# A change to a kernel

A Trainium2 kernel in raw Bass for eight cores. Each change is traced through the code before it is run; then its result is given, and at the end why.

## The inputs

From the reference program:

~~~python
D_MODEL = 1024
BATCH = 8
SEQ = 4096
DEPTH = 1
N_META = 16
BLOCK = 128
WINDOW = 128
HEAD_DIM = 64
A_HEADS = D_MODEL // 256
A_V_DIM = 2 * HEAD_DIM
A_WIDTH = A_HEADS * A_V_DIM
B_HEADS = D_MODEL // 128
B_KV_HEADS = max(1, B_HEADS // 4)
B_GROUP = B_HEADS // B_KV_HEADS
B_WIDTH = B_HEADS * HEAD_DIM
D_FF = -(-8 * D_MODEL // (3 * 256)) * 256
EPS = 1e-6
QA_W = A_HEADS * 2 * HEAD_DIM
KA_W = A_HEADS * 2 * HEAD_DIM
VA_W = A_WIDTH
QB_W = B_WIDTH
KB_W = B_KV_HEADS * HEAD_DIM
VB_W = B_KV_HEADS * HEAD_DIM
GATE_W = D_MODEL
PROJ_W = QA_W + KA_W + VA_W + QB_W + KB_W + VB_W + 2 * GATE_W
def setup_inputs(seed: int = 0) -> dict:
    key = jax.random.key(seed)
    ks = jax.random.split(key, 20)
    def w(k, shape, fan_in):
        return jax.random.normal(k, shape, jnp.float32) * (fan_in ** -0.5)
    def gain(k, shape):
        return 1.0 + 0.02 * jax.random.normal(k, shape, jnp.float32)
    return {
        "x": jax.random.normal(ks[0], (BATCH, SEQ, D_MODEL), jnp.float32),
        "meta_tokens": jax.random.normal(ks[1], (N_META, D_MODEL), jnp.float32),
        "norm_mix": gain(ks[2], (DEPTH, D_MODEL)),
        "w_in": w(ks[3], (DEPTH, D_MODEL, PROJ_W), D_MODEL),
        "lambda_q1": 0.1 * jax.random.normal(ks[4], (DEPTH, HEAD_DIM), jnp.float32),
        "lambda_k1": 0.1 * jax.random.normal(ks[5], (DEPTH, HEAD_DIM), jnp.float32),
        "lambda_q2": 0.1 * jax.random.normal(ks[6], (DEPTH, HEAD_DIM), jnp.float32),
        "lambda_k2": 0.1 * jax.random.normal(ks[7], (DEPTH, HEAD_DIM), jnp.float32),
        "subln_gain": gain(ks[8], (DEPTH, A_V_DIM)),
        "sink_logits": 0.5 * jax.random.normal(ks[9], (DEPTH, B_HEADS), jnp.float32),
        "w_branch_a": w(ks[10], (DEPTH, A_WIDTH, D_MODEL), A_WIDTH),
        "w_branch_b": w(ks[11], (DEPTH, B_WIDTH, D_MODEL), B_WIDTH),
        "w_out": w(ks[12], (DEPTH, D_MODEL, D_MODEL), D_MODEL),
        "norm_ffn": gain(ks[13], (DEPTH, D_MODEL)),
        "w_ff_gate": w(ks[14], (DEPTH, D_MODEL, D_FF), D_MODEL),
        "w_ff_up": w(ks[15], (DEPTH, D_MODEL, D_FF), D_MODEL),
        "w_ff_down": w(ks[16], (DEPTH, D_FF, D_MODEL), D_FF),
        "norm_final": gain(ks[17], (D_MODEL,)),
    }
~~~

## The kernel

This version passes the check below. Parts that the changes do not touch are left out, as marked.

~~~python
import numpy as np
import ml_dtypes
import concourse.bass as bass
import concourse.mybir as mybir
from concourse.bass_utils import run_bass_kernel_spmd
F32 = mybir.dt.float32
BF16 = mybir.dt.bfloat16
AF = mybir.ActivationFunctionType
ALU = mybir.AluOpType
AX = mybir.AxisListType
D = 1024
SEQ = 4096
NMETA = 16
L = SEQ + NMETA
DFF = 2816
PROJ_W = 4352
# ... lines 17 to 19 left out
SLOPE_B = [2.0 ** (-1.0 * (i + 1)) for i in range(8)]
NEG = -8.0 * 30000.0 * 16.0
# ... lines 22 to 28 stand in the diff
        self.nc = nc
        self.off = base
        self.limit = limit
        self.n = 0
    def alloc(self, name, shape, dt):
        nbytes = int(np.prod(shape[1:])) * (2 if dt == BF16 else 4)
        o = (self.off + 63) // 64 * 64
        assert o + nbytes <= self.limit, (name, o, nbytes, self.limit)
        self.off = o + nbytes
        self.n += 1
        return self.nc.alloc_sbuf_tensor_at(f"{name}_{self.n}", list(shape), dt, offset=o)
# ... lines 40 to 47 left out
        for qb in range(4):
# ... lines 49 to 63 left out
def first_order():
    jobs, order = [], []
    def job(kind, t, i, on):
        jobs.append(dict(j=len(jobs), kind=kind, t=t, i=i, on=on))
        order.append(("job", jobs[-1]))
    for kb in range(5):
        order.append(("turn", kb))
    for t in range(8):
# ... lines 72 to 75 left out
        job("KB", t, 0, "v")
        for i in range(4):
            job("V", t, i, "v")
# ... lines 79 to 90 stand in the diff
            job("KBm", t, 0, "a")
            job("Vm", t, 0, "v")
            job("VBm", t, 0, "v")
# ... lines 94 to 98 left out
def attention_items():
    tiles = []
    n = grp = nbias = 0
    for T in range(8):
        items = []
        for hi, h in enumerate(HEADS):
# ... lines 105 to 109 left out
            for gi, (gname, blocks) in enumerate(groups):
                for bi, blk in enumerate(blocks):
                    items.append(dict(br="A", n=n, T=T, h=h, kv=T * 4 + hi, gname=gname, blk=blk, first=(bi == 0),
                                      last=(bi == len(blocks) - 1), first_group=(gi == 0),
# ... lines 114 to 119 left out
        for i in range(4 * T, 4 * T + 4):
            kinds = [(-1, -1)] + ([(0, i - 1)] if i > 0 else []) + [(1, i)] + ([(2, i + 1)] if i < 31 else [])
            for ti, (ty, j) in enumerate(kinds):
                items.append(dict(br="B", n=n, T=T, i=i, ty=ty, blk=j, first=(ti == 0), last=(ti == len(kinds) - 1),
                                  grp=grp, rows=16 if ty < 0 else 128, bias=False, nb=nbias, head_start=False,
                                  tile_start=False))
# ... lines 126 to 130 left out
def kv_range(T, h):
    slope = SLOPE_A[h]
    blocks = ([j for j in range(0, 4 * T) if slope * (128.0 * (4 * T - j - 1) + 1.0) < THR] + list(range(4 * T, 4 * T + 4))
              + [j for j in range(4 * T + 4, 32) if slope * (128.0 * (j - 4 * T - 4) + 1.0) < THR])
# ... lines 135 to 149 stand in the diff
            for part in range(2):
                yield "W", T, blk, half, part
# ... lines 152 to 156 left out
        for sel in range(2):
            for part in range(2):
                yield "gu", T, f, sel, part
    for half in range(2):
        for blk in range(4):
            for k in range(6):
                yield "dn", T, half, blk, k
def ring_job(step):
# ... lines 165 to 170 stand in the diff
        return step[:4], step[4] == 0, step[4] == 1
    if k == "dn":
        return step[:4], step[4] == 0, step[4] == 5
# ... lines 174 to 176 left out
class Order:
    def __init__(self, tiles):
        self.tiles = tiles
        self.steps = []
        self.at = dict(pe=0.0, act=0.0, dve=0.0, pool=0.0)
        self.ready = {("q", 0): 20.0}
        self.bank = [0.0, 0.0]
        self.jobs = 0
        self.of = {}
        self.later = []
        self.done = set()
    def run(self, engine, need, cost):
        t = max([self.at[engine]] + [self.ready.get(n, 0.0) for n in need]) + cost
        self.at[engine] = t
        return t
    def claim(self, name):
        self.of[name] = self.jobs % 2
        self.jobs += 1
    def emit(self, st):
        self.steps.append(st)
        self.done.add(st if st[0] not in "sv" else (st[0], st[1]["n"]))
        k, rd = st[0], self.ready
# ... lines 199 to 220 left out
        elif k == "fin":
            T, h, kk = st[1:]
# ... lines 223 to 233 left out
        else:
            name, first, last = ring_job(st)
# ... lines 236 to 243 left out
            if k == "dn" and st[4] == 5:
                cost = 0.434
# ... lines 246 to 265 stand in the diff
                if half == 1:
                    self.later.append(("sq", T, blk))
# ... lines 268 to 272 left out
            elif k == "gu":
                T, f = st[1:3]
                self.bank[self.of["gu", T, f, 0]] = self.run("dve", [("tg", T, f)], 0.69) + 0.1
                self.bank[b] = rd["hid", T] = self.run("dve", ["job"], 0.69) + 0.1
            elif k == "dn":
                T, half, blk = st[1:4]
# ... lines 279 to 287 stand in the diff
            T, blk = st[1:]
            rd["sqa"] = self.run("act", [("W", T, blk)], 1.25) + 0.1
            rd["rs", T, blk] = self.run("pool", ["sqa"], 1.7) + 0.1
# ... lines 291 to 299 left out
        elif k == "fo":
            T, blk = st[1:]
            t = self.run("dve", [("fo", T, blk)], 1.3) + 0.1
            rd["lx", T + 1, blk] = t + 5.0
            if T < 7:
                self.later.append(("lx", T + 1, blk))
# ... lines 306 to 323 stand in the diff
            return [("hs", st[1], st[2])]
        if k == "gu" and st[2:] == (0, 0, 0):
            return [("mT", st[1])]
# ... lines 327 to 329 left out
    def may(self, st):
        k, done = st[0], self.done
        if k == "v":
            it = st[1]
            if it["br"] == "A" and it["last"] and it["first_group"]:
                return not any(x[0] == "fin" and x[3] < 2 for x in self.later)
            if it["br"] == "B" and it["last"] and it["i"] >= 2:
# ... lines 337 to 344 stand in the diff
            return hn == 0 or ("yt", (hn - 1) // 4, HEADS[(hn - 1) % 4]) in done
        elif k in ("yt", "bt"):
# ... lines 347 to 363 left out
    def when(self, st):
        k, rd = st[0], self.ready
        if k == "s":
            it = st[1]
            need = [("half", it["n"] - 1)] + ([("q", it["T"])] if it["tile_start"] else [])
# ... lines 369 to 377 left out
        elif k in ("rs", "fo", "lx"):
            need = [st]
        else:
            name, first, last = ring_job(st)
# ... lines 382 to 386 left out
    def build(self):
        att = []
        items = [it for tile in self.tiles for it in tile]
        for it in items:
# ... lines 391 to 396 left out
        for k, it in att:
# ... lines 398 to 400 left out
        for i, (k, it) in enumerate(att):
# ... lines 402 to 404 left out
        part = []
        for T in range(-1, 8):
# ... lines 407 to 459 left out
def ring_tables(steps):
    jobs = {}
    for st in steps:
        name, first, last = ring_job(st)
# ... lines 464 to 466 left out
    for st in steps:
        name, first, last = ring_job(st)
# ... lines 469 to 484 left out
def build_nc():
    nc = bass.Bass("TRN2", target_bir_lowering=False)
    def din(name, shape, dt=F32):
        return nc.dram_tensor(name, list(shape), dt, kind="ExternalInput").ap()
    x = din("x", [SEQ, D])
    meta = din("meta_tokens", [NMETA, D])
    w_in = din("w_in", [D, PROJ_W])
    w_ba = din("w_branch_a", [512, D])
    w_bb = din("w_branch_b", [512, D])
    w_out = din("w_out", [D, D])
    w_g = din("w_ff_gate", [D, DFF])
    w_u = din("w_ff_up", [D, DFF])
    w_d = din("w_ff_down", [DFF, D])
# ... lines 498 to 507 left out
    out = nc.dram_tensor("out", [SEQ, D], F32, kind="ExternalOutput").ap()
    w_scr = nc.dram_tensor("w_scr", [UNITS, 128, 2048], BF16, kind="Internal").ap()
    k_scr = nc.dram_tensor("k_scr", [4, 128, 4096], BF16, kind="Internal").ap()
# ... lines 511 to 517 stand in the diff
        return PS3[:, i, :]
    def bankb(i):
        return PSF.ap()[:, i * 512:(i + 1) * 512].bitcast(BF16)
    A = Arena(nc, SBUF_LO, SBUF_HI)
# ... lines 522 to 554 left out
    ybb = [A.alloc("ybb", [128, 512], BF16) for _ in range(2)]
    area_g = A.off + 2112
    A1 = Arena(nc, area_a, area_g)
# ... lines 558 to 595 stand in the diff
    accv = acc[:].rearrange("p (q s) c -> p q s c", s=2)
    def sem(name):
        return nc.alloc_semaphore(name)
    d_id, d_const, v_lam, a_lam, v_chain, p_ones = sem("d_id"), sem("d_const"), sem("v_lam"), sem("a_lam"), sem("v_chain"), sem("p_ones")
    d_xt = [sem(f"d_xt{i}") for i in range(4)]
    a_sq, p_rs, v_xs, t_tr, v_zh = sem("a_sq"), sem("p_rs"), sem("v_xs"), sem("t_tr"), sem("v_zh")
# ... lines 602 to 617 stand in the diff
    tiles = attention_items()
# ... lines 619 to 625 stand in the diff
    def oreg(s, qb):
        ri = qb * 2 + s
        return 3 + ri // 3, (ri % 3) * 129, ri
    def sbank(n, half):
        return (2 * n + half) % 3
    def rbank(name):
# ... lines 632 to 657 stand in the diff
            return [unit(st[1], "W", st[3], 0), unit(st[1], "W", st[3], 1)]
        if st[0] == "gu" and st[2] % 2 == 1 and st[4] == 1:
            return [unit(st[1], "gu", st[2], st[3])]
# ... lines 661 to 663 left out
    def program_tensor(pe):
        pe.wait_ge(d_id, 32)
        seen = set()
        for what, arg in order1:
            if what == "turn":
# ... lines 669 to 672 left out
                if kb >= 2:
                    pe.wait_ge(v_zh, kb - 1)
# ... lines 675 to 701 left out
            for c in range(8):
# ... lines 703 to 726 left out
                elif kind == "Q":
                    ins = pe.matmul(bank(b), lhsT=Wq[:, c, i * 128:(i + 1) * 128], rhs=Zt[t][:, c, :],
                                    start=(c == 0), stop=(c == 7))
                else:
# ... lines 731 to 737 stand in the diff
                on, count = ring_no[j - 2]["free"]
                if on == "a":
                    pe.wait_ge(a_free, count)
                else:
                    pe.wait_ge(v_free, count)
        def weights(u):
            pe.wait_ge(d_w[u % NW], 16 * (u // NW + 1))
            return Wr[u % NW]
        for st in steps:
# ... lines 747 to 755 left out
                if it["tile_start"]:
# ... lines 757 to 779 left out
            elif k == "v":
# ... lines 781 to 799 left out
                ins.then_inc(t_pv, 1)
            elif k == "yt":
# ... lines 802 to 807 left out
                ins.then_inc(t_job, 1)
            elif k == "bt":
                T, i = st[1:]
                claim(st)
                pe.wait_ge(v_g, [it["grp"] for it in tiles[T] if it["br"] == "B" and it["i"] == i][0] + 1)
                for cc in range(4):
# ... lines 814 to 827 stand in the diff
                T, f, br = st[1:]
                claim(st)
                w = weights(unit(T, "Y", f, br))
                if f == 0 and br == 0:
                    pe.wait_ge(v_free, max([freed(("yt", T, h)) for h in HEADS] +
# ... lines 833 to 836 left out
                ins.then_inc(t_job, 1)
            elif k == "W":
                T, blk, half, part = st[1:]
# ... lines 840 to 842 left out
                if blk == 0 and half == 0 and part == 0:
                    pe.wait_ge(p_m, 8 * (T + 1))
# ... lines 845 to 858 left out
            elif k == "gu":
                T, f, sel, part = st[1:]
# ... lines 861 to 871 left out
            elif k == "dn":
                T, half, blk, kk = st[1:]
# ... lines 874 to 876 left out
                nf = 4 if kk < 5 else 2
# ... lines 878 to 888 left out
    def program_scalar(act):
# ... lines 890 to 898 left out
        for what, arg in order1:
# ... lines 900 to 910 left out
                continue
# ... lines 912 to 923 stand in the diff
                               func=AF.Copy).then_inc(a_first, 1)
# ... lines 925 to 928 left out
        for st in steps:
            k = st[0]
            if k == "s":
                it = st[1]
                n, rows, T, blk = it["n"], it["rows"], it["T"], it["blk"]
                if n >= 2:
                    act.wait_ge(t_pv, n - 1)
                for half in range(2):
                    if it["bias"]:
                        act.wait_ge(v_b, 2 * it["nb"] + half + 1)
                    elif half == 0:
                        act.wait_ge(t_s, n + 1)
                    if it["br"] == "A" and it["gname"] != "diag":
                        h = it["h"]
                        col = h * 32 + (4 * T - blk) if it["gname"] == "below" else 128 + h * 32 + (blk - 4 * T - 4)
                        act.activation(out=Pt[n % 2][:, half, :], in_=PS3[:, sbank(n, half), :], func=AF.Exp, scale=0.125,
                                       bias=cst[:, col:col + 1]).then_inc(a_p, 1)
                    else:
# ... lines 947 to 959 stand in the diff
                act.wait_ge(v_free, freed(("W", T, blk, 1)))
# ... lines 961 to 967 left out
            elif k == "gu" and st[3] == 0 and st[4] == 1:
                T, f = st[1:3]
                act.wait_ge(t_job, ring[st[:4]]["j"] + 1)
                if T * 22 + f >= 2:
                    pT, pf = divmod(T * 22 + f - 2, 22)
                    act.wait_ge(v_free, freed(("gu", pT, pf, 1)))
                act.activation(out=tg[f % 2][:, :], in_=bank(rbank(st[:4])), func=AF.Tanh, scale=0.5).then_inc(a_tg, 1)
# ... lines 975 to 983 left out
    def program_vector(ve):
# ... lines 985 to 1046 left out
        for st in steps:
            k = st[0]
            if k == "s" and st[1]["bias"]:
                it = st[1]
                ve.wait_ge(t_s, it["n"] + 1)
                for s in range(2):
                    sb = PS3[:, sbank(it["n"], s), :]
                    off = 384 - 128 * (it["blk"] - 4 * it["T"])
# ... lines 1055 to 1101 left out
            elif k == "fin":
                T, h, kk = st[1:]
# ... lines 1104 to 1112 left out
                elif kk == 3:
                    ve.wait_ge(p_sq, hn + 1)
                    ve.tensor_reduce(out=ss4[:, 0, :], in_=t4[:, :, :], axis=AX.X, op=ALU.add).then_inc(v_ss, 1)
                elif kk == 4:
                    ve.wait_ge(p_ss, hn + 1)
                    if hn > 0:
                        ve.wait_ge(t_job, ring["yt", (hn - 1) // 4, HEADS[(hn - 1) % 4]]["j"] + 1)
                    for qb in range(4):
# ... lines 1121 to 1126 stand in the diff
                if T > 0:
                    ve.wait_ge(t_job, ring["Y", T - 1, 7, 1]["j"] + 1)
                ve.tensor_copy(out=yT[:, h, :], in_=bankb(rbank(st))[:, 0:512]).then_inc(v_free, 1)
            elif k == "bt":
                T, i = st[1:]
                ve.wait_ge(t_job, ring[st]["j"] + 1)
                ve.tensor_copy(out=yT[:, 4:8, (i % 4) * 128:(i % 4 + 1) * 128],
# ... lines 1134 to 1144 stand in the diff
                ve.wait_ge(t_job, ring[st[:4]]["j"] + 1)
                ve.wait_ge(d_x[blk], 16 * (T + 1))
                ve.scalar_tensor_tensor(out=h1[:, blk, half * 512:(half + 1) * 512], in0=bank(rbank(st[:4])), scalar=0.5,
                                        in1=h1[:, blk, half * 512:(half + 1) * 512], op0=ALU.mult, op1=ALU.add).then_inc(v_free, 1)
            elif k == "rs":
# ... lines 1150 to 1152 left out
                if m >= 2:
                    ve.wait_ge(t_job, ring["tr", (m - 2) // 4, (m - 2) % 4]["j"] + 1)
                ve.tensor_scalar(out=hsb[blk % 2][:, :], in0=h1[:, blk, :], scalar1=stt[:, blk, 2:3], scalar2=None,
                                 op0=ALU.mult).then_inc(v_hs, 1)
            elif k == "tr":
                T, blk = st[1:]
                pv = bankb(rbank(st)).rearrange("p (c t) -> p c t", t=128)
                ve.wait_ge(t_job, ring[st]["j"] + 1)
                ve.tensor_tensor(out=mT[:, :, blk * 128:(blk + 1) * 128], in0=pv[:, :, :],
                                 in1=gffn[:, :].unsqueeze(2).broadcast_to([128, 8, 128]), op=ALU.mult).then_inc(v_free, 1)
# ... lines 1163 to 1171 left out
            elif k == "dn" and st[4] == 5:
                T, half, blk = st[1:4]
# ... lines 1174 to 1181 left out
    def program_gpsimd(po):
# ... lines 1183 to 1192 left out
        po.dma_start(out=Wk[:], in_=w_in[:, 512:1024].rearrange("(c p) n -> p c n", p=128)).then_inc(d_wk, 16)
        def load_weights(k):
            if k == 0:
                po.dma_start(out=Wkvb[:], in_=w_in[:, 2048:2304].rearrange("(c p) n -> p c n", p=128)).then_inc(d_wkvb, 16)
            elif k == 1:
                po.dma_start(out=Wv[:], in_=w_in[:, 1024:1536].rearrange("(c p) n -> p c n", p=128)).then_inc(d_wv, 16)
            elif k == 2:
                po.dma_start(out=Wq[:], in_=w_in[:, 0:512].rearrange("(c p) n -> p c n", p=128)).then_inc(d_wq, 16)
            else:
                for g in range(2):
                    for r in range(4):
# ... lines 1204 to 1235 stand in the diff
            po.wait_ge(a_sq, kb + 1)
# ... lines 1237 to 1247 stand in the diff
            T, h = kv // 4, HEADS[kv % 4]
            b0, b1 = kv_range(T, h)
# ... lines 1250 to 1252 left out
        po.wait_ge(a_first, count1["a"])
        po.wait_ge(v_first, count1["v"])
# ... lines 1255 to 1281 stand in the diff
                if hn > 0:
                    po.wait_ge(v_y, hn)
# ... lines 1284 to 1288 left out
            elif k == "fin" and st[3] == 2:
# ... lines 1290 to 1292 left out
                po.tensor_tensor(out=yv4[:, :, :], in0=yv4[:, :, :], in1=t4[:, :, :], op=ALU.add).then_inc(p_chain, 1)
# ... lines 1294 to 1304 left out
            elif k == "fsq":
# ... lines 1306 to 1320 stand in the diff
                sp.wait_ge(v_xs, kb - 3)
            sp.dma_start(out=xt[kb % 4][:, :], in_=x[(kb - 1) * 128:kb * 128, :]).then_inc(d_xt[kb % 4], 16)
        sp.dma_start(out=xt[0][:16, :], in_=meta).then_inc(d_xt[0], 16)
        load_block(1)
        sp.dma_start(out=ident[:], in_=ident_d).then_inc(d_id, 16)
        load_block(2)
        sp.dma_start(out=gmix[:], in_=n_mix.rearrange("(c p) -> p c", p=128), allow_slow_non_contiguous=True).then_inc(d_id, 16)
# ... lines 1328 to 1337 left out
        for what, arg in order1:
# ... lines 1339 to 1346 left out
            if kind == "K" and i == 3:
# ... lines 1348 to 1353 stand in the diff
                sp.wait_ge(a_first, jb["done"])
                sp.dma_start(out=qa_scr[t], in_=qst[0][:]).then_inc(d_qst[0], 16)
            elif kind == "QB" and i == 3:
                sp.wait_ge(a_first, jb["done"])
                sp.dma_start(out=qb_scr[t], in_=qst[1][:]).then_inc(d_qst[1], 16)
        sp.wait_ge(t_first, NJ1)
        sp.wait_ge(a_first, count1["a"])
        sp.wait_ge(v_first, count1["v"])
# ... lines 1362 to 1420 stand in the diff
                load_x(T, blk)
            elif k == "fo":
                T, blk = st[1:]
# ... lines 1424 to 1433 stand in the diff
                        nu += 1
                        sp.wait_ge(t_u, nu)
                    else:
                        sp.wait_ge(t_job, ring[ring_job(st)[0]]["j"] + 1)
                    load_unit(u + NW)
        for blk in range(4):
            sp.wait_ge(d_out[blk], 16 * 8)
# ... lines 1441 to 1466 left out
~~~

## The check

Each version is built for the chip and then run in the instruction-level simulator with its race detector on. The run must end, and the outputs must be finite and agree with the reference within bounds. A version can fail by a data race, a semaphore race, a deadlock, NaN or inf, wrong values, a read of memory that it has not written, or a refusal by the build. The simulator fills memory that was never written with NaN and refuses most reads of bytes that still belong to an earlier tile. The race detector takes semaphore waits and drains, with what follows from them, as order. Queue order serves between TensorE's matmuls and transposes, except in the row-tile case below; on another engine it does not order a compute instruction's write after an earlier compute instruction's read, whatever the distance. It also counts as data races, when nothing orders them, two engines on one PSUM bank and 32-partition quadrant, reads included; two matmuls from different row tiles of one tiling mode into one bank and quadrant; and two Pool instructions in which different Q7 cores both read or both write the same 16 partitions, the cores being counted from each operand's start partition. A wait on an engine's compute instruction covers its earlier compute instructions. Most reads of SBUF or PSUM bytes last written under another tensor's name are refused, padding included.

## Change 1, to the kernel above

~~~diff
--- before.py
+++ after.py
@@ -22,7 +22,8 @@
 THR = 60.0
 HEADS = (3, 2, 1, 0)
 NW = 9
-UNITS = 42
+UNITS = 50
+NSG = 5
 SBUF_LO, SBUF_HI = 16512, 229344
 class Arena:
     def __init__(self, nc, base, limit):
@@ -79,12 +80,14 @@
             job("VB", t, i, "a")
             if i in (1, 3) and t < 7:
                 order.append(("turn", 6 + 4 * t + i // 2))
-        for h in range(4):
-            job("Q", t, h, "a")
+        if t == 0:
+            for h in range(4):
+                job("Q", t, h, "a")
         if t < 7:
             order.append(("turn", 8 + 4 * t))
-        for r in range(4):
-            job("QB", t, r, "a")
+        if t == 0:
+            for r in range(4):
+                job("QB", t, r, "a")
         if t == 0:
             for h in range(4):
                 job("Km", t, h, "a")
@@ -135,15 +138,21 @@
     return min(blocks), max(blocks) + 1
 def fill_steps(T):
     if T < 0:
-        for t in range(8):
-            for f in range(8):
-                for br in range(2):
-                    for part in range(2):
-                        yield "G", t, f, br, part
-        yield ("gates_done",)
+        for t in range(1, 8):
+            for i in range(8):
+                for part in range(2):
+                    yield "Q", t, i, part
         return
+    ahead = NSG - 1
+    for f in range(ahead):
+        for br in range(2):
+            for part in range(2):
+                yield "G", T, f, br, part
     for f in range(8):
         for br in range(2):
+            if f + ahead < 8:
+                for part in range(2):
+                    yield "G", T, f + ahead, br, part
             yield "Y", T, f, br
     for blk in range(4):
         for half in range(2):
@@ -165,6 +174,8 @@
     k = step[0]
     if k == "G":
         return step[:4], step[4] == 0, step[4] == 1
+    if k == "Q":
+        return step[:3], step[3] == 0, step[3] == 1
     if k == "W":
         return step[:4], step[4] == 0, step[4] == 1
     if k == "gu":
@@ -246,20 +257,20 @@
             rd["job"] = self.run("pe", ["bank"] + self.needs(st), cost) + 0.15
             if not last:
                 return
-            if k == "G":
-                if st[1:4] == (0, 7, 1):
-                    rd["q", 1] = rd["job"] + 25.0
-                self.bank[b] = self.run("act", ["job"], 0.6) + 0.1
+            if k == "Q":
+                self.bank[b] = self.run("dve", ["job"], 0.69) + 0.1
+                if st[2] == 7:
+                    rd["q", st[1]] = self.bank[b] + 15.0
+            elif k == "G":
+                self.bank[b] = rd["gt", st[1:4]] = self.run("act", ["job"], 0.6) + 0.1
             elif k in ("yt", "bt"):
                 self.bank[b] = self.run("dve", ["job"], 0.45) + 0.1
             elif k == "Y":
                 T, f, br = st[1:]
-                self.bank[b] = self.run("dve", ["job"], 0.69) + 0.1
+                self.bank[b] = self.run("dve", ["job", ("gt", st[1:])], 0.69) + 0.1
                 if br == 1:
                     rd["m"] = self.bank[b]
                     rd["m", T] = rd["m"] = self.run("pool", ["m"], 1.3) + 0.1
-                    if f == 0:
-                        rd["sg", T, 7] = rd["m"] + 8.0
             elif k == "W":
                 T, blk, half = st[1:4]
                 self.bank[b] = rd["W", T, blk] = self.run("dve", ["job"], 0.69) + 0.1
@@ -279,9 +290,6 @@
                 self.bank[b] = rd["dn", T, blk] = self.run("dve", ["job"], 0.69) + 0.1
                 if half == 1:
                     self.later.append(("fsq", T, blk))
-                    if blk == 3:
-                        for f in range(2, 7):
-                            rd["sg", T + 1, f] = rd["job"] + 3.0 + 3.0 * (f - 1)
     def other(self, st):
         k, rd = st[0], self.ready
         if k == "sq":
@@ -306,18 +314,12 @@
         elif k == "lx":
             T, blk = st[1:]
             rd["x", T, blk] = rd["lx", T, blk] + 6.0
-        elif k == "gates_done":
-            t = max(self.at.values())
-            for f in range(2, 7):
-                rd["sg", 0, f] = t + 4.0 + 3.0 * f
     def needs(self, st):
         k = st[0]
         if k == "yt":
             return [("yt", st[1], st[2])]
         if k == "bt":
             return [("bt", st[2])]
-        if k == "Y":
-            return [("sg", st[1], st[2])]
         if k == "W":
             return [("m", st[1]), ("x", st[1], st[2])]
         if k == "tr":
@@ -337,8 +339,8 @@
                 return ("bt", (it["i"] - 2) // 4, it["i"] - 2) in done
         elif k == "s":
             it = st[1]
-            if it["tile_start"] and it["T"] == 1:
-                return ("G", 0, 7, 1, 1) in done
+            if it["tile_start"] and it["T"] >= 1:
+                return ("Q", it["T"], 7, 1) in done
         elif k == "fin" and st[3] == 4:
             T, h = st[1:3]
             hn = T * 4 + HEADS.index(h)
@@ -511,7 +513,7 @@
     v_scr = nc.dram_tensor("v_scr", [4, 128, 32, 129], BF16, kind="Internal").ap()
     qa_scr = nc.dram_tensor("qa_scr", [8, 128, 4, 512], BF16, kind="Internal").ap()
     qb_scr = nc.dram_tensor("qb_scr", [8, 128, 4, 512], BF16, kind="Internal").ap()
-    g_scr = nc.dram_tensor("g_scr", [64, 128, 2, 512], F32, kind="Internal").ap()
+    z_scr = nc.dram_tensor("z_scr", [8, 128, 4096], BF16, kind="Internal").ap()
     PSF = nc.alloc_psum_tensor("psf", [128, 8 * 512], F32)
     PS3 = PSF.ap().rearrange("p (b n) -> p b n", n=512)
     def bank(i):
@@ -558,38 +560,41 @@
     A1.n = 100
     Wk = A1.alloc("Wk", [128, 8, 512], BF16)
     Wv = A1.alloc("Wv", [128, 8, 512], BF16)
-    Wq = A1.alloc("Wq", [128, 8, 512], BF16)
-    Wqb = A1.alloc("Wqb", [128, 8, 512], BF16)
     Wkvb = A1.alloc("Wkvb", [128, 8, 256], BF16)
     xt = [A1.alloc("xt", [128, D], F32) for _ in range(4)]
     xs = [A1.alloc("xs", [128, D], BF16) for _ in range(2)]
-    qst = [A1.alloc("qst", [128, 4, 512], BF16) for _ in range(2)]
     kst = A1.alloc("kst", [128, 4, 512], BF16)
     vst = A1.alloc("vst", [128, 4, 4, 129], BF16)
     lamt = A1.alloc("lamt", [128, 4, 64], F32)
     lamj = A1.alloc("lamj", [128, 2, 64], F32)
-    G = Arena(nc, area_g, SBUF_HI)
-    G.n = 200
-    Zt = [G.alloc("Zt", [128, 8, 512], BF16) for _ in range(8)]
-    Wg = G.alloc("Wg", [128, 8, 2048], BF16)
-    gst = [G.alloc("gst", [128, 512], F32) for _ in range(4)]
-    B = Arena(nc, area_g, SBUF_HI)
+    B = Arena(nc, area_g + 8192, SBUF_HI)
     B.n = 300
     QT1 = B.alloc("qt1", [128, 4, 512], BF16)
     QTb1 = B.alloc("qtb1", [128, 4, 512], BF16)
-    sgD = [B.alloc("sgG", [128, 2, 512], F32) for _ in range(2)]
-    Wr = [B.alloc("Wr", [128, 2048], BF16) for _ in range(4)]
+    Wr14 = [B.alloc("Wr", [128, 2048], BF16) for _ in range(4)]
     h1 = B.alloc("h1", [128, 4, D], F32)
     mT = B.alloc("mT", [128, 8, 512], BF16)
     hsb = [B.alloc("hsb", [128, D], BF16) for _ in range(2)]
     tg = [B.alloc("tg", [128, 512], F32) for _ in range(2)]
     hid_at = B.off
     hidT = B.alloc("hidT", [128, 22, 512], BF16)
-    Wr += [B.alloc("Wr", [128, 2048], BF16) for _ in range(NW - 4)]
+    Wr0 = B.alloc("Wr", [128, 2048], BF16)
+    qst_at = B.off
+    Wr58 = [B.alloc("Wr", [128, 2048], BF16) for _ in range(NW - 5)]
+    Wr = [Wr0] + Wr14 + Wr58
+    G = Arena(nc, area_g, qst_at)
+    G.n = 200
+    Zt = [G.alloc("Zt", [128, 8, 512], BF16) for _ in range(8)]
+    assert G.off <= hid_at
+    G.off = hid_at
+    Wq = G.alloc("Wq", [128, 8, 512], BF16)
+    Wqb = G.alloc("Wqb", [128, 8, 512], BF16)
+    Q = Arena(nc, qst_at, SBUF_HI)
+    Q.n = 500
+    qst = [Q.alloc("qst", [128, 4, 512], BF16) for _ in range(4)]
     H = Arena(nc, hid_at, B.off)
     H.n = 400
-    sgH = [H.alloc("sgG", [128, 2, 512], F32) for _ in range(5)]
-    sgG = sgD + sgH
+    sgG = [H.alloc("sgG", [128, 2, 512], F32) for _ in range(NSG)]
     QT = [QT0, QT1]
     QTb = [QTb0, QTb1]
     neglam = lams[:, 4:5]
@@ -602,16 +607,16 @@
     p_half, p_chain = sem("p_half"), sem("p_chain")
     v_rr, p_acc, p_sq = sem("v_rr"), sem("p_acc"), sem("p_sq")
     v_ss, p_ss, p_rs2, p_rsf = sem("v_ss"), sem("p_ss"), sem("p_rs2"), sem("p_rsf")
-    d_wk, d_wkvb, d_wv, d_wq, d_wqb, d_wg = sem("d_wk"), sem("d_wkvb"), sem("d_wv"), sem("d_wq"), sem("d_wqb"), sem("d_wg")
+    d_wk, d_wkvb, d_wv, d_wq, d_wqb = sem("d_wk"), sem("d_wkvb"), sem("d_wv"), sem("d_wq"), sem("d_wqb")
     t_first, a_first, v_first = sem("t_first"), sem("a_first"), sem("v_first")
-    d_kst, d_vst, d_qst, d_scr = sem("d_kst"), sem("d_vst"), [sem("d_qst0"), sem("d_qst1")], [sem(f"d_scr{i}") for i in range(4)]
+    d_kst, d_vst, d_zst, d_z = sem("d_kst"), sem("d_vst"), sem("d_zst"), sem("d_z")
+    d_qst, d_scr = [sem(f"d_qst{i}") for i in range(4)], [sem(f"d_scr{i}") for i in range((UNITS + 5) // 6)]
     d_tab, d_q, d_kv = sem("d_tab"), [sem("d_q0"), sem("d_q1")], [sem("d_kv0"), sem("d_kv1")]
     t_s, v_b, a_p, t_pv, v_g = sem("t_s"), sem("v_b"), sem("a_p"), sem("t_pv"), sem("v_g")
     v_y = sem("v_y")
     t_job, a_free, v_free = sem("t_job"), sem("a_free"), sem("v_free")
-    d_gst = [sem(f"d_gst{i}") for i in range(4)]
     d_w, t_u = [sem(f"d_w{i}") for i in range(NW)], sem("t_u")
-    d_sg, d_x, d_out = [sem(f"d_sg{i}") for i in range(7)], [sem(f"d_x{i}") for i in range(4)], [sem(f"d_out{i}") for i in range(4)]
+    d_x, d_out = [sem(f"d_x{i}") for i in range(4)], [sem(f"d_out{i}") for i in range(4)]
     p_m, a_sq2, v_hs, a_tg, a_sqf, v_o = sem("p_m"), sem("a_sq2"), sem("v_hs"), sem("a_tg"), sem("a_sqf"), sem("v_o")
     jobs1, order1, count1 = first_order()
     NJ1 = len(jobs1)
@@ -619,7 +624,6 @@
     steps = Order(tiles).build()
     ring, ring_no = ring_tables(steps)
     NCONST = 9
-    GLAST = ring["G", 7, 7, 1]["j"]
     first_b = min(it["grp"] for it in tiles[0] if it["br"] == "B")
     def block_rows(kb):
         return 16 if kb == 0 else 128
@@ -632,26 +636,41 @@
         return 6 + ring[name]["j"] % 2
     def freed(name):
         return ring[name]["free"][1]
-    def gate_slot(T, f):
-        if f in (0, 7):
-            return 0, 2 * T + (1 if f == 0 else 2)
-        return f, T + 1
     def unit(T, kind, *a):
+        if kind == "G":
+            pair, br = a
+            return T * UNITS + (0, 2, 4, 8)[pair] + br * (1, 1, 2, 1)[pair]
         if kind == "Y":
             f, br = a
-            return T * UNITS + (f // 4) * 2 + br
+            return T * UNITS + (5 + 2 * br if f < 4 else 10 + br)
         if kind == "W":
             half, part = a
-            return T * UNITS + 4 + half * 2 + part
+            return T * UNITS + 12 + half * 2 + part
         if kind == "gu":
             f, sel = a
-            return T * UNITS + 8 + f // 2 * 2 + sel
+            return T * UNITS + 16 + f // 2 * 2 + sel
         half, k = a
-        return T * UNITS + 30 + half * 6 + k
-    def scr_group(u):
-        return 0 if u < 8 else 1 if u < 18 else 2 if u < 30 else 3
-    SCR_ALL = (8, 10, 12, 12)
+        return T * UNITS + 38 + half * 6 + k
+    source = {}
+    for i in range(8):
+        source[unit(0, "G", i // 2, i % 2)] = ("G", i // 2, i % 2)
+        if i < 4:
+            source[unit(0, "Y", i // 2 * 4, i % 2)] = ("Y", i // 2, i % 2)
+            source[unit(0, "W", i // 2, i % 2)] = ("W", i // 2, i % 2)
+    for i in range(22):
+        source[unit(0, "gu", i // 2 * 2, i % 2)] = ("gu", i // 2, i % 2)
+    for i in range(12):
+        source[unit(0, "dn", i // 6, i % 6)] = ("dn", i // 6, i % 6)
+    assert len(source) == UNITS
+    def load_q_at(T):
+        at = [i for i, st in enumerate(steps) if st == ("Q", T, 7, 1)]
+        if T >= 2:
+            at += [i for i, st in enumerate(steps) if st[0] == "v" and st[1]["T"] == T - 2 and st[1]["br"] == "B"]
+        return max(at)
+    q_at = {load_q_at(T): T for T in range(1, 8)}
     def units_done(st):
+        if st[0] == "G" and st[2] % 2 == 1 and st[4] == 1:
+            return [unit(st[1], "G", st[2] // 2, st[3])]
         if st[0] == "Y" and st[2] in (3, 7):
             return [unit(st[1], "Y", st[2], st[3])]
         if st[0] == "W" and st[2] == 3 and st[4] == 1:
@@ -731,7 +750,6 @@
                     ins = pe.matmul(bank(b), lhsT=Wqb[:, c, i * 128:(i + 1) * 128], rhs=Zt[t][:, c, :],
                                     start=(c == 0), stop=(c == 7))
             ins.then_inc(t_first, 1)
-        pe.wait_ge(d_wg, 64)
         def claim(name):
             j = ring[name]["j"]
             if j >= 2:
@@ -814,14 +832,28 @@
                     ins = pe.transpose(out=bankb(rbank(st))[:, cc * 128:(cc + 1) * 128],
                                        in_=ybb[i % 2][:, cc * 128:(cc + 1) * 128], identity=ident[:, :])
                 ins.then_inc(t_job, 1)
+            elif k == "Q":
+                t, i, part = st[1:]
+                name = st[:3]
+                if part == 0:
+                    claim(name)
+                wq = Wq if i < 4 else Wqb
+                for c in range(4 * part, 4 * part + 4):
+                    ins = pe.matmul(bank(rbank(name)), lhsT=wq[:, c, i % 4 * 128:(i % 4 + 1) * 128], rhs=Zt[t][:, c, :],
+                                    start=(c == 0), stop=(c == 7))
+                if part == 1:
+                    ins.then_inc(t_job, 1)
             elif k == "G":
-                t, f, br, part = st[1:]
+                T, f, br, part = st[1:]
                 name = st[:4]
                 if part == 0:
                     claim(name)
+                if f == 0 and br == 0 and part == 0 and T > 0:
+                    pe.wait_ge(d_z, 16 * T)
+                w = weights(unit(T, "G", f // 2, br))
                 for c in range(4 * part, 4 * part + 4):
-                    ins = pe.matmul(bank(rbank(name)), lhsT=Wg[:, c, br * 1024 + f * 128:br * 1024 + (f + 1) * 128],
-                                    rhs=Zt[t][:, c, :], start=(c == 0), stop=(c == 7))
+                    ins = pe.matmul(bank(rbank(name)), lhsT=w[:, c * 256 + f % 2 * 128:c * 256 + (f % 2 + 1) * 128],
+                                    rhs=Zt[0][:, c, :], start=(c == 0), stop=(c == 7))
                 if part == 1:
                     ins.then_inc(t_job, 1)
             elif k == "Y":
@@ -912,12 +944,8 @@
             kind, t, i, b = jb["kind"], jb["t"], jb["i"], jb["j"] % 6
             act.wait_ge(t_first, jb["j"] + 1)
             if kind == "Q":
-                if i == 0 and t > 0:
-                    act.wait_ge(d_qst[0], 16 * t)
                 act.activation(out=qst[0][:, i, :], in_=bank(b), func=AF.Copy).then_inc(a_first, 1)
             elif kind == "QB":
-                if i == 0 and t > 0:
-                    act.wait_ge(d_qst[1], 16 * t)
                 act.activation(out=qst[1][:, i, :], in_=bank(b), func=AF.Copy).then_inc(a_first, 1)
             elif kind == "VB":
                 act.activation(out=Vb[:, 1 + 4 * t + i, :, 0:64], in_=bank(b)[:, 0:128].rearrange("p (g d) -> p g d", d=64),
@@ -947,13 +975,11 @@
                         act.activation(out=Pt[n % 2][:rows, half, :], in_=PS3[:rows, sbank(n, half), :], func=AF.Exp,
                                        scale=0.125).then_inc(a_p, 1)
             elif k == "G" and st[4] == 1:
-                t, f, br, part = st[1:]
-                q = t * 8 + f
+                T, f, br, part = st[1:]
                 act.wait_ge(t_job, ring[st[:4]]["j"] + 1)
-                g = 2 * q + br
-                if g >= 4:
-                    act.wait_ge(d_gst[g % 4], 16 * (g // 4))
-                act.activation(out=gst[g % 4][:, :], in_=bank(rbank(st[:4])), func=AF.Tanh, scale=0.5).then_inc(a_free, 1)
+                if f >= NSG:
+                    act.wait_ge(p_m, 8 * T + f - NSG + 1)
+                act.activation(out=sgG[f % NSG][:, br, :], in_=bank(rbank(st[:4])), func=AF.Tanh, scale=0.5).then_inc(a_free, 1)
             elif k == "sq":
                 T, blk = st[1:]
                 m = T * 4 + blk
@@ -1121,6 +1147,13 @@
                         ins = ve.scalar_tensor_tensor(out=ybf4[:, qb, :], in0=yv4[:, qb, :], scalar=ss4[:, 1, qb:qb + 1],
                                                       in1=subln[:, :], op0=ALU.mult, op1=ALU.mult)
                     ins.then_inc(v_y, 1)
+            elif k == "Q" and st[3] == 1:
+                t, i, part = st[1:]
+                qb = (2 * t + i // 4) % 4
+                ve.wait_ge(t_job, ring[st[:3]]["j"] + 1)
+                if i % 4 == 0 and t >= 2:
+                    ve.wait_ge(d_qst[qb], 16 * (t // 2))
+                ve.tensor_copy(out=qst[qb][:, i % 4, :], in_=bank(rbank(st[:3]))).then_inc(v_free, 1)
             elif k == "yt":
                 T, h = st[1:]
                 ve.wait_ge(t_job, ring[st]["j"] + 1)
@@ -1134,11 +1167,10 @@
                                in_=bankb(rbank(st))[:, 0:512].rearrange("p (c t) -> p c t", t=128)).then_inc(v_free, 1)
             elif k == "Y":
                 T, f, br = st[1:]
-                slot, use = gate_slot(T, f)
+                sg = sgG[f % NSG]
                 ve.wait_ge(t_job, ring[st]["j"] + 1)
-                if br == 0:
-                    ve.wait_ge(d_sg[slot], 16 * use)
-                ve.scalar_tensor_tensor(out=sgG[slot][:, br, :], in0=sgG[slot][:, br, :], scalar=1.0, in1=bank(rbank(st)),
+                ve.wait_ge(a_free, freed(("G", T, f, br)))
+                ve.scalar_tensor_tensor(out=sg[:, br, :], in0=sg[:, br, :], scalar=1.0, in1=bank(rbank(st)),
                                         op0=ALU.add, op1=ALU.mult).then_inc(v_free, 1)
             elif k == "W" and st[4] == 1:
                 T, blk, half = st[1:4]
@@ -1204,32 +1236,26 @@
                         po.dma_start(out=Wqb[:, :, r * 128 + g * 64:r * 128 + (g + 1) * 64],
                                      in_=w_in[:, 1536 + (g * 4 + r) * 64:1536 + (g * 4 + r + 1) * 64].rearrange("(c p) d -> p c d", p=128)
                                      ).then_inc(d_wqb, 16)
-        def load_wg(j):
-            po.dma_start(out=Wg[:, :, j * 512:(j + 1) * 512],
-                         in_=w_in[:, 2304 + j * 512:2304 + (j + 1) * 512].rearrange("(c p) n -> p c n", p=128)).then_inc(d_wg, 16)
         def cast_unit(u):
-            if u < 4:
-                wsrc = (w_ba, w_bb)[u % 2]
-                po.dma_start(out=w_scr[u].rearrange("p (c n) -> p c n", n=512),
-                             in_=wsrc[:, (u // 2) * 512:(u // 2 + 1) * 512].rearrange("(c p) n -> p c n", p=128)
-                             ).then_inc(d_scr[scr_group(u)], 16)
-            elif u < 8:
-                half, part = (u - 4) // 2, u % 2
-                po.dma_start(out=w_scr[u].rearrange("p (c n) -> p c n", n=512),
-                             in_=w_out[part * 512:(part + 1) * 512, half * 512:(half + 1) * 512].rearrange("(c p) n -> p c n", p=128)
-                             ).then_inc(d_scr[scr_group(u)], 16)
-            elif u < 30:
-                pair, sel = (u - 8) // 2, u % 2
-                wsrc = (w_g, w_u)[sel]
-                po.dma_start(out=w_scr[u].rearrange("p (c n) -> p c n", n=256),
-                             in_=wsrc[:, pair * 256:(pair + 1) * 256].rearrange("(c p) n -> p c n", p=128)
-                             ).then_inc(d_scr[scr_group(u)], 16)
+            kind, a, b = source[u]
+            if kind == "G":
+                at = 2304 + b * 1024 + a * 256
+                to = w_scr[u].rearrange("p (c n) -> p c n", n=256)
+                of = w_in[:, at:at + 256].rearrange("(c p) n -> p c n", p=128)
+            elif kind == "Y":
+                to = w_scr[u].rearrange("p (c n) -> p c n", n=512)
+                of = (w_ba, w_bb)[b][:, a * 512:(a + 1) * 512].rearrange("(c p) n -> p c n", p=128)
+            elif kind == "W":
+                to = w_scr[u].rearrange("p (c n) -> p c n", n=512)
+                of = w_out[b * 512:(b + 1) * 512, a * 512:(a + 1) * 512].rearrange("(c p) n -> p c n", p=128)
+            elif kind == "gu":
+                to = w_scr[u].rearrange("p (c n) -> p c n", n=256)
+                of = (w_g, w_u)[b][:, a * 256:(a + 1) * 256].rearrange("(c p) n -> p c n", p=128)
             else:
-                half, kk = (u - 30) // 6, (u - 30) % 6
-                nf = 4 if kk < 5 else 2
-                po.dma_start(out=w_scr[u, :, 0:nf * 512].rearrange("p (c n) -> p c n", n=512),
-                             in_=w_d[kk * 512:kk * 512 + nf * 128, half * 512:(half + 1) * 512].rearrange("(c p) n -> p c n", p=128)
-                             ).then_inc(d_scr[scr_group(u)], 16)
+                nf = 4 if b < 5 else 2
+                to = w_scr[u, :, 0:nf * 512].rearrange("p (c n) -> p c n", n=512)
+                of = w_d[b * 512:b * 512 + nf * 128, a * 512:(a + 1) * 512].rearrange("(c p) n -> p c n", p=128)
+            po.dma_start(out=to, in_=of).then_inc(d_scr[u // 6], 16)
         po.wait_ge(p_half, 1)
         for kb in range(33):
             rows = block_rows(kb)
@@ -1237,11 +1263,11 @@
             root(stt[:rows, 4 + kb % 4, 0:1], stt[:rows, kb % 4, 0:1], EPS).then_inc(p_rs, 1)
             if 2 <= kb < 6:
                 load_weights(kb - 2)
-            elif 8 <= kb < 12:
-                load_wg(kb - 8)
-            elif kb >= 12 and kb % 2 == 0:
-                cast_unit((kb - 12) // 2)
+            elif kb >= 10 and kb % 2 == 0:
+                cast_unit((kb - 10) // 2)
         def load_q(T):
+            for i in range(2 * T, 2 * T + 2):
+                po.wait_ge(d_qst[i % 4], 16 * (T // 2 + 1))
             po.dma_start(out=QT[T % 2][:], in_=qa_scr[T]).then_inc(d_q[T % 2], 16)
             po.dma_start(out=QTb[T % 2][:], in_=qb_scr[T]).then_inc(d_q[T % 2], 16)
         def load_kv(kv):
@@ -1255,27 +1281,27 @@
         po.wait_ge(v_zh, 33)
         po.wait_ge(d_kst, 128)
         po.wait_ge(d_vst, 128)
-        po.wait_ge(d_qst[0], 128)
-        po.wait_ge(d_qst[1], 128)
         load_q(0)
         load_kv(0)
         load_kv(1)
-        for st in steps:
+        for si, st in enumerate(steps):
             k = st[0]
+            if si in q_at:
+                T = q_at[si]
+                po.wait_ge(t_job, ring["Q", T, 7]["j"] + 1)
+                if T >= 2:
+                    po.wait_ge(t_pv, tiles[T - 2][-1]["n"] + 1)
+                load_q(T)
             if k == "v":
                 it = st[1]
                 if it["br"] == "A" and it["last"] and it["last_group"] and it["kv"] + 2 < 32:
                     po.wait_ge(t_pv, it["n"] + 1)
                     load_kv(it["kv"] + 2)
-                if it["br"] == "B" and it["last"] and it["i"] % 4 == 3 and 2 <= it["T"] + 2 < 8:
-                    po.wait_ge(t_pv, it["n"] + 1)
-                    load_q(it["T"] + 2)
-            elif k == "G" and st[3:] == (1, 1):
-                if st[1:3] == (0, 7):
-                    po.wait_ge(t_job, ring[st[:4]]["j"] + 1)
-                    load_q(1)
-                if st[2] % 2 == 1 and st[1] > 0 and 7 + st[1] * 4 + st[2] // 2 < 30:
-                    cast_unit(7 + st[1] * 4 + st[2] // 2)
+            elif k == "Q" and st[3] == 1 and st[2] % 2 == 1 and st[1] * 4 + st[2] // 2 < 28:
+                cast_unit(12 + (st[1] - 1) * 4 + st[2] // 2)
+            elif k == "gu" and st[1] == 0 and st[3:] == (0, 1) and st[2] < 14:
+                po.wait_ge(t_job, ring[st[:4]]["j"] + 1)
+                cast_unit(36 + st[2])
             elif k == "fin" and st[3] == 1:
                 hn = st[1] * 4 + HEADS.index(st[2])
                 po.wait_ge(v_rr, hn + 1)
@@ -1306,15 +1332,11 @@
                 T, blk = st[1:]
                 po.wait_ge(a_sqf, T * 4 + blk + 1)
                 root(stt[:, 4 + blk, 2:3], stt[:, 4 + blk, 0:1], EPS).then_inc(p_rsf, 1)
-            elif k == "W" and st[1] == 0 and st[3:] == (1, 1):
-                cast_unit(38 + st[2])
             elif k == "Y" and st[3] == 1:
                 T, f = st[1:3]
-                if T == 0:
-                    cast_unit(30 + f)
-                slot, use = gate_slot(T, f)
+                sg = sgG[f % NSG]
                 po.wait_ge(v_free, freed(st))
-                po.tensor_tensor(out=mT[:, f, :], in0=sgG[slot][:, 0, :], in1=sgG[slot][:, 1, :], op=ALU.add).then_inc(p_m, 1)
+                po.tensor_tensor(out=mT[:, f, :], in0=sg[:, 0, :], in1=sg[:, 1, :], op=ALU.add).then_inc(p_m, 1)
     def program_sync(sp):
         def load_block(kb):
             if kb >= 4:
@@ -1348,6 +1370,9 @@
                 sp.wait_ge(v_first, jb["done"])
                 sp.dma_start(out=k_scr[:, :, 512 * t:512 * (t + 1)].rearrange("h p n -> p h n"), in_=kst[:]).then_inc(d_kst, 16)
             elif kind == "V" and i == 3:
+                if t > 0:
+                    sp.wait_ge(v_zh, 5 + 4 * t)
+                    sp.dma_start(out=z_scr[t].rearrange("p (c n) -> p c n", n=512), in_=Zt[t][:]).then_inc(d_zst, 16)
                 sp.wait_ge(v_first, jb["done"])
                 sp.dma_start(out=v_scr[:, :, 4 * t:4 * t + 4, :].rearrange("h p k n -> p h k n"), in_=vst[:]).then_inc(d_vst, 16)
             elif kind == "Q" and i == 3:
@@ -1362,59 +1387,44 @@
         sp.wait_ge(v_zh, 33)
         sp.wait_ge(d_kst, 128)
         sp.wait_ge(d_vst, 128)
-        sp.wait_ge(d_qst[0], 128)
-        sp.wait_ge(d_qst[1], 128)
+        sp.wait_ge(d_qst[0], 16)
+        sp.wait_ge(d_qst[1], 16)
         sp.dma_start(out=wtab[:], in_=wt_d).then_inc(d_tab, 16)
         sp.dma_start(out=bwt[:].rearrange("p t g n -> p (t g n)"), in_=bwt_d).then_inc(d_tab, 16)
         def load_unit(u):
             w = u % UNITS
-            n = 1024 if w in (35, 41) else 2048
+            n = 1024 if w in (43, 49) else 2048
             if u < UNITS:
-                sp.wait_ge(d_scr[scr_group(u)], 16 * SCR_ALL[scr_group(u)])
+                sp.wait_ge(d_scr[u // 6], 16 * min(6, UNITS - u // 6 * 6))
             sp.dma_start(out=Wr[u % NW][:, 0:n], in_=w_scr[w][:, 0:n]).then_inc(d_w[u % NW], 16)
-        def load_gates(T, f):
-            slot = gate_slot(T, f)[0]
-            sp.dma_start(out=sgG[slot][:], in_=g_scr[T * 8 + f]).then_inc(d_sg[slot], 16)
         def load_x(T, blk):
             m = T * 4 + blk
             sp.dma_start(out=h1[:, blk, :], in_=x[128 * m:128 * (m + 1), :]).then_inc(d_x[blk], 16)
         nu = 0
+        load_unit(0)
         for st in steps:
             k = st[0]
-            if k == "G" and st[4] == 1:
-                t, f, br = st[1:4]
-                g = (t * 8 + f) * 2 + br
-                sp.wait_ge(a_free, freed(st[:4]))
-                sp.dma_start(out=g_scr[g // 2, :, br, :], in_=gst[g % 4][:]).then_inc(d_gst[g % 4], 16)
-                if (f, br) == (7, 1) and t >= 1:
-                    sp.wait_ge(t_job, ring[st[:4]]["j"] + 1)
-                    if t == 1:
-                        for i in range(4):
-                            sp.wait_ge(d_gst[i], 16)
-                        load_gates(0, 0)
-                        load_gates(0, 1)
-                    elif t < 4:
-                        load_unit(2 * t - 4)
-                        load_unit(2 * t - 3)
-                    elif t == 5:
-                        for blk in range(4):
-                            load_x(0, blk)
-            elif k == "gates_done":
-                for i in range(4):
-                    sp.wait_ge(d_gst[i], 16 * 32)
-                for f in range(2, 7):
-                    load_gates(0, f)
-                for u in range(4, NW):
-                    load_unit(u)
-            elif k == "Y" and st[2:] == (1, 1):
+            if k == "Q" and st[2] % 4 == 3 and st[3] == 1:
+                t, i = st[1:3]
+                sp.wait_ge(v_free, freed(st[:3]))
+                sp.dma_start(out=(qa_scr, qb_scr)[i // 4][t], in_=qst[(2 * t + i // 4) % 4][:]).then_inc(d_qst[(2 * t + i // 4) % 4], 16)
+                if st == ("Q", 3, 7, 1):
+                    for u in range(1, 5):
+                        load_unit(u)
+                elif st == ("Q", 5, 7, 1):
+                    for blk in range(4):
+                        load_x(0, blk)
+                elif st == ("Q", 7, 7, 1):
+                    for i in range(4):
+                        sp.wait_ge(d_qst[i], 16 * 4)
+                    for u in range(5, NW):
+                        load_unit(u)
+            elif k == "G" and st[2:] == (7, 1, 1) and st[1] < 7:
                 T = st[1]
-                sp.wait_ge(p_m, 8 * T + 1)
-                load_gates(T, 7)
-            elif k == "W" and st[2:] == (0, 1, 1) and st[1] < 7:
-                T = st[1]
-                sp.wait_ge(p_m, 8 * T + 8)
-                load_gates(T + 1, 0)
-                load_gates(T + 1, 1)
+                if T == 0:
+                    sp.wait_ge(d_zst, 16 * 7)
+                sp.wait_ge(t_job, ring[st[:4]]["j"] + 1)
+                sp.dma_start(out=Zt[0][:], in_=z_scr[T + 1].rearrange("p (c n) -> p c n", n=512)).then_inc(d_z, 16)
             elif k == "lx":
                 T, blk = st[1:]
                 sp.wait_ge(d_out[blk], 16 * T)
@@ -1424,10 +1434,6 @@
                 m = T * 4 + blk
                 sp.wait_ge(v_o, m + 1)
                 sp.dma_start(out=out[128 * m:128 * (m + 1), :], in_=h1[:, blk, :]).then_inc(d_out[blk], 16)
-            if k == "dn" and st[2:] == (1, 3, 5) and st[1] < 7:
-                sp.wait_ge(t_job, ring[st[:4]]["j"] + 1)
-                for f in range(2, 7):
-                    load_gates(st[1] + 1, f)
             for u in units_done(st):
                 if u + NW < 8 * UNITS:
                     if st[0] == "dn" and st[4] < 5:
~~~

### Trace

1. The hunks in order.
 - Constants: `UNITS` 42 to 50, `NSG = 5`.
 - `first_order`: Q and QB run only for t == 0.
 - `fill_steps`: T < 0 yields Q for t 1..7; G moves into each tile, four f ahead of Y.
 - `ring_job`: Q added. The `Order` hunks change cost estimates, and `may` gates a tile start on `("Q", T, 7, 1)`.
 - DRAM: `g_scr` becomes `z_scr`.
 - SBUF: arenas G, B, Q and H are rearranged; `gst`, `Wg` and `sgD` go; `qst` has four slots.
 - Semaphores: `d_zst` and `d_z` are added, `d_qst` goes from two to four and `d_scr` from four to nine; `d_gst`, `d_sg` and `d_wg` go.
 - `unit`, `source`, `load_q_at`: new numbering.
 - PE: new Q step; G reads `Wr` and `Zt[0]`.
 - ScalarE: tanh goes straight to `sgG`. VectorE: Q copies, and Y waits `a_free`.
 - Pool: new cast schedule and `load_q`. SP: `z_scr` stores, Q stores, `Zt[0]` reloads, new unit loads.

2. Layout from area_g, in bytes. `Zt[t]` is 8192 at 8192·t, ending at 65536. B starts at 8192: QT1 and QTb1 to 16384, `Wr14` to 32768, h1 to 49152, mT to 57344, hsb to 61440, tg to 65536 = hid_at. So QT1/QTb1 lie on Zt[1], Wr[1..4] on Zt[2..3], h1 on Zt[4..5], mT on Zt[6], hsb/tg on Zt[7]. `assert G.off <= hid_at` holds with equality. hidT takes 22528 and Wr0 4096, so qst_at is 92160; Wr58 ends at 108544. The old B also ended at 65536 + 22528 + 20480 = 108544. Wq and Wqb take 16384 of hid_at, `sgG` 20480 of it. Space closes.

3. Unit ring. G pairs use 0,1 / 2,3 / 4,6 / 8,9; Y uses 5,7,10,11; W 12..15; gu 16..37; dn 38..49: fifty distinct. Units 0..8 are loaded first. Unit 9 follows the end of unit 0 at G f=1 and is first used at G f=6. Unit 17 follows unit 8, finished at G f=7. The short units are 38+5 = 43 and 49, as `load_unit` says. No load is triggered after its use.

4. Casts. Even kb 10..32 gives 0..11; Q t=1..6 gives 12..35; gu f=0..13 gives 36..49. The last `d_scr` group has 2 units and `min(6, 50 - 48)` is 2. Unit 36 is loaded after unit 27 (gu f=11), while its group ends with cast 41 at f=5. Unit 42 is loaded after unit 33 (f=17); its group ends with cast 47 at f=11. No cycle.

5. Gate slots. ScalarE for f=5 waits `p_m >= 8*T+1`, which is Pool's sum for f=0, and that Y step precedes G f=5. f=7 waits 8T+3, and Y f=2 precedes it. For the next tile f < 5 has no direct wait, but PE waited `p_m, 8*(T+1)` at W before the G job whose `t_job` ScalarE awaits. VectorE reads a slot after `pe`'s job and `a_free`. Closed, the ring table's left-out lines taken as giving Q to VectorE and G to ScalarE.

6. qst slots. t even uses 0,1 and t odd uses 2,3. VectorE at t=2 waits `d_qst >= 16` (store of t=0), at t=3 16 (t=1), at t=7 48. `load_q(1)` waits slots 2 and 3 at 16; `load_q(7)` waits 64. SP waits 64 on each before loading units 5..8 over the same bytes. Each slot has four stores, so 64 is exact, and no two stores of one slot are in flight together. Closed.

7. Q operands: VectorE `tensor_copy` from fp32 PSUM to bf16 SBUF is legal. Wq lies under `sgG[0..3]`; the first tanh awaits a PE job issued after all Q jobs, so those reads are over.

8. Zt[0] reload: SP waits the last G job's `t_job`, then loads; PE waits `d_z, 16 * T`. For T == 0 SP first waits `d_zst, 16 * 7`, all seven stores. The read of `z_scr` is thus ordered after its write.

9. The stores themselves read SBUF: `sp.dma_start(out=z_scr[t]..., in_=Zt[t][:]).then_inc(d_zst, 16)` for t = 1..7. What orders the end of those reads before Zt[1..7] are overwritten? The printed `d_zst` wait stands only at step `("G", 0, 7, 1, 1)`.
 - QT1: Pool's `load_q(1)` waits `d_qst[2]`, `d_qst[3]` and `t_job` of Q(1,7), then writes Zt[1]'s bytes. That job proves PE's reads ended, not the DMA's.
 - Wr[1..4]: SP loads them at Q(3,7), after `v_free` and without `d_zst`.
 - h1: `load_x(0, blk)` at Q(5,7), likewise.
 - mT: Pool writes f=0 at Y(0,0,1), over Zt[6], and that step precedes G(0,7).
 Each write comes in the program before anyone waits for `d_zst`.

10. Could another wait cover it? SP and Pool wait `d_vst` at 128, and each V store was issued on SP after that t's z store. The Trainium skill's DMA page states that completion is not FIFO per issuing engine and that two DMAs through one engine are not ordered for data. It does also say that, within one queue of one SDMA engine, a later descriptor's completion implies an earlier one has finished reading. Both stores have 128 SBUF partitions, so on the chip the old bytes would probably be safe. The check's detector, however, takes semaphore waits as order and does not let queue order on such an engine place a write after an earlier read. `d_vst` is a different semaphore raised by different DMAs, so as stated it gives no order to the z store's read. The read of Zt[1] and the write of QT1 remain unordered.

11. Remaining places. Each z store waits `v_zh, 5 + 4 * t`, the count for the four turns of that block plus the earlier ones, so it reads written data. `load_q_at` takes the later of Q(T,7) and the last B value step of T-2, and Pool waits both; the tile start is gated by `may`. No deadlock was found.

12. Weighing: arithmetic, ring order and semaphore counts close. The outstanding fault is the missing completion wait between the `z_scr` stores and reuse of Zt[1..7], met first at `load_q(1)` or the Wr loads. It does not depend on values and would be reported whatever the timing. The doubt is whether the detector credits a later V store's completion for the earlier store's read. Forecast: a data race on SBUF.

Verdict before the run: it fails with a data race (chance of passing: 33 in 100).

### Result

The version passed the check. It also gave the right result on a Trainium2 chip.

## Why change 1 passed

A near version failed with a data race:

~~~text
RaceCondition: Single-core race (core 0)
WRITE(Wr_305_97) without proper synchronization with prior op READ(Zt_204_114) which is PE instruction #1387, but this WRITE is only synchronized with PE instructions through #1386. The current op is SDMA packets on HWDGE queue of SP (qSPDynamicHW) engines 0,1,2,3,4,5,6,7,8,9,10,11,12,13,14,15 (#78 on engine 0).
Prior Instruction I-1737 :  PE Matmult out=[dt.float32@psf_set+3072:[[4096, 128], [1, 512]]] in=[dt.bfloat16@Zt_204_114_set:[[4096, 128], [1, 512]], dt.bfloat16@Wq_209_119_set:[[4096, 128], [1, 128]]] start_tensor_calc=True stop_tensor_calc=False tile_size=(128, 128) tile_position=(0, 0) 
[cut]
~~~

From that version to this one:

~~~diff
--- before.py
+++ after.py
@@ -1409,8 +1409,8 @@
                 sp.wait_ge(v_free, freed(st[:3]))
                 sp.dma_start(out=(qa_scr, qb_scr)[i // 4][t], in_=qst[(2 * t + i // 4) % 4][:]).then_inc(d_qst[(2 * t + i // 4) % 4], 16)
-                if st == ("Q", 2, 7, 1):
+                if st == ("Q", 3, 7, 1):
                     for u in range(1, 5):
                         load_unit(u)
-                elif st == ("Q", 4, 7, 1):
+                elif st == ("Q", 5, 7, 1):
                     for blk in range(4):
                         load_x(0, blk)
~~~

The new layout puts `Wr14`, `h1`, `mT`, `hsb`, `tg`, `QT1` and `QTb1` on the bytes of `Zt[1]` to `Zt[7]`, so each first write there must come after PE's Q matmuls on that `Zt`. By 8192-byte slots, Wr[1..4] cover `Zt[2]` and `Zt[3]`, and `h1` covers `Zt[4]` and `Zt[5]`.

SP loads units 1 to 4 at `if st == ("Q", 3, 7, 1):`, after `sp.wait_ge(v_free, freed(st[:3]))`. That count belongs to VectorE's copy of the job, which waited `t_job` of Q(3,7), so PE has finished with both. The `h1` load at `("Q", 5, 7, 1)` works alike.

The near version loaded the units at Q(2,7), while PE still had t = 3 to read. The message fits: a write of a `Wr` tensor by SP's queue against a PE read of a `Zt` tensor with `Wq`, `start=True`, PSUM offset 3072 (bank 6), one PE instruction beyond the covered #1386. Counting from `B.n = 300` and `G.n = 200`, Wr_305 is Wr[3], Zt_204 is Zt[3] and Wq_209 is `Wq`, read from its start, so this is Wr[3] against Q(3,0), whose first matmul follows Q(2,7)'s last.

The z stores' reads of `Zt` come before the V stores on the same SP queue; SP and Pool wait `d_vst` at 128. Likely the detector credits that wait for those reads; the pass agrees.

The trace in hindsight. Step 10 went wrong. It names `sp.wait_ge(d_vst, 128)`, with each V store issued after that t's z store on the same queue, and cites the DMA page: a later descriptor's completion means an earlier one on that engine and queue has finished reading. It then dismissed this by taking the check's sentence about queue order on "another engine" to cover DMA queues, which was never tested. Both stores have the 128 partitions outermost on the SBUF and the DRAM side, so they use all 16 engines, and both Pool and SP wait eight V stores before any of those overwrites.

Step 9 also said of `Wr` only that SP loads it at Q(3,7), "after `v_free` and without `d_zst`". It never asked which `Zt` PE still had to read, the question on which the near version failed. Step 8's Zt[0] order and step 2's overlay were right, and from them slots 2 to 3 and 4 to 5 could have been matched to Q(3,7) and Q(5,7). Step 7 was loose in placing `Wq` under `sgG[0..3]`: `Wq` lies under `sgG[0..1]` and `Wqb` under `sgG[2..3]`, which leaves its conclusion as it was.

To carry over. When buffers are overlaid on operands still in use, match each new load's trigger to the last reader of exactly those bytes; for an earlier DMA's read, check whether a waited later DMA on the same queue and engines covers it, as the DMA page states.
